# A change to a kernel

A Trainium2 kernel in Tile for eight cores. Each change is traced through the code before it is run; then its result is given, and at the end why.

## The inputs

From the reference program:

~~~python
D_MODEL = 1024
BATCH = 1
SEQ = 1024
DEPTH = 1
CTX_LEN = 256
GRID_W = 64
CHUNK = 2 * GRID_W
ROWS_PER_CHUNK = CHUNK // GRID_W
D_SSM = D_MODEL // 2
SSM_GROUP = 16
N_SSM_GROUPS = D_SSM // SSM_GROUP
SSM_STATE = 64
D_SGU = D_MODEL // 2
N_SGU_GROUPS = 8
SGU_GROUP = D_SGU // N_SGU_GROUPS
D_IN = 2 * D_SSM + 3 * D_SGU + 2 * D_MODEL
DEEPNORM_ALPHA = (2.0 * DEPTH) ** 0.25
DEEPNORM_BETA = (8.0 * DEPTH) ** -0.25
LN_EPS = 1e-6
DT_MIN = 1e-3
DT_MAX = 1e-1
kernel_name = 'hybrid_s5_sgu_parallel_gated_prefix_dit'
~~~

The reference program's inputs, by name, type and shape, before any split over the cores:

~~~text
x: bfloat16 [1, 1024, 1024]
c: bfloat16 [1, 1024]
ctx: bfloat16 [1, 256, 1024]
c_ctx: bfloat16 [1024]
w_mod: bfloat16 [1, 1024, 3072]
b_mod: bfloat16 [1, 3072]
w_in: bfloat16 [1, 1024, 4608]
b_in: bfloat16 [1, 4608]
ssm_lam_re: bfloat16 [1, 2, 32, 64]
ssm_lam_im: bfloat16 [1, 2, 32, 64]
ssm_log_dt: bfloat16 [1, 2, 32]
ssm_b_re: bfloat16 [1, 2, 32, 64, 16]
ssm_b_im: bfloat16 [1, 2, 32, 64, 16]
ssm_c_re: bfloat16 [1, 2, 32, 16, 64]
ssm_c_im: bfloat16 [1, 2, 32, 16, 64]
ssm_d: bfloat16 [1, 512]
glu_w: bfloat16 [1, 512, 512]
glu_b: bfloat16 [1, 512]
sgu_ln_g: bfloat16 [1, 512]
sgu_ln_b: bfloat16 [1, 512]
sgu_w: bfloat16 [1, 8, 128, 128]
sgu_b: bfloat16 [1, 8, 128]
w_branch_a: bfloat16 [1, 512, 1024]
w_branch_b: bfloat16 [1, 512, 1024]
w_out: bfloat16 [1, 1024, 1024]
b_out: bfloat16 [1, 1024]
ln_g: bfloat16 [1, 1024]
ln_b: bfloat16 [1, 1024]
~~~

## The kernel

This version passes the check below. Parts that the changes do not touch are left out, as marked.

~~~python
import math
from concourse import mybir
import concourse.bass as bass
import concourse.masks as masks
from concourse.replica_groups import get_cc_xor_peer_info
ALL = ("core_a", "core_b", "hbm")
ALPHA = 2.0 ** 0.25
EPS = 1e-6
MAGIC = 1.5 * 2.0 ** 23
TWO_PI = 6.283184
AF = mybir.ActivationFunctionType
OP = mybir.AluOpType
BF = mybir.dt.bfloat16
F32 = mybir.dt.float32
def input_shard_spec():
    return {
        "x": (None, ALL, None),
        "ctx": (None, ALL, None),
        "w_mod": (None, None, ALL),
        "b_mod": (None, ALL),
        "sgu_ln_g": (None, ALL),
        "sgu_ln_b": (None, ALL),
        "sgu_w": (None, ALL, None, None),
        "sgu_b": (None, ALL, None),
    }
def kernel(tc, ins, outs):
    nc = tc.nc
    V, S, P, T, SY = nc.vector, nc.scalar, nc.gpsimd, nc.tensor, nc.sync
    GRP = [list(range(8))]
    out = outs[0]
    with tc.sbuf_pool(name="sb", bufs=1) as sb, tc.psum_pool(name="ps", bufs=8) as pp:
        body(tc, ins, out, sb, pp)
def body(tc, ins, out, sb, pp):
    nc = tc.nc
    V, S, P, T, SY = nc.vector, nc.scalar, nc.gpsimd, nc.tensor, nc.sync
    GRP = [list(range(8))]
    cnt = [0]
    def t(shape, dt=BF):
        cnt[0] += 1
        return sb.tile(shape, dt, name=f"t{cnt[0]}")
    def ps():
        return pp.tile([128, 512], F32, name="bank")
    def psb():
        return pp.tile([128, 1024], BF, name="bank")
# ... lines 45 to 48 left out
    YB = t([128, 4, 128])
    ZG = t([128, 16, 128])
    GG = t([128, 4, 128])
    fin = t([128, 8, 1024])
    shared = [modAll[:], uR[:], hT[0][:], hT[1][:], stA[:], YB[:], ZG[:], GG[:], fin[:]]
    with tc.manual_schedule(), tc.collective(replica_groups=GRP, shared_outs=shared, sems=16) as cc:
        slots = list(cc.sems)
        def xchg(dst, src, **kw):
            recv = slots.pop()
            inc = cc.remote_dma_broadcast_einops(dst, src, remote_sem=recv, **kw)
            cc.wait_inc(recv, inc, acquire=[dst])
        x_sb = t([128, 1024])
        c_sb = t([32, 1024])
        c_nat = t([16, 128])
        wmod = t([128, 8, 384])
        bmod = t([1, 384])
        lam = t([8, 2, 2, 64]); ldt = t([128, 8])
        w_in = ins["w_in"][0].rearrange("(k p) n -> p k n", p=128)
        wu = t([128, 8, 512]); wz = t([128, 8, 512])
        B1 = t([128, 8, 16]); B2 = t([128, 8, 16])
        Cn = t([128, 192])
        rows = t([19, 128]); grow = t([8, 128]); borow = t([1, 1024])
        ogB = t([128, 1024]); obB = t([128, 1024])
        wv = t([128, 8, 192]); wg = t([128, 8, 256])
        bvrow = t([1, 192])
        sw_nat = t([128, 128])
        lng = t([128, 64]); lnb = t([128, 64])
        gluw = t([128, 4, 512])
        wo = t([128, 8, 1024])
        b_in = ins["b_in"][:, :]
        r8 = lambda a: a.rearrange("o (k p) -> (o k) p", p=128)
        dmy = t([1, 2], F32)
        V.memset(dmy[:], 0.0)
        wmv = ins["w_mod"][0].rearrange("(k p) n -> p k n", p=128)
        SY.dma_start(out=c_nat[0:8, :], in_=r8(ins["c"][:, :]))
        S.dma_start(out=c_nat[8:16, :], in_=ins["c_ctx"].rearrange("(k p) -> k p", p=128))
        SY.dma_start(out=wmod[:, 0:4], in_=wmv[:, 0:4])
        S.dma_start(out=c_sb[:], in_=ins["ctx"][0])
        S.dma_start(out=x_sb[:], in_=ins["x"][0])
        S.dma_start(out=wmod[:, 4:8], in_=wmv[:, 4:8])
        S.activation(dmy[:, 0:1], dmy[:, 1:2], AF.Tanh)
        pid = SY.partition_id()
        own = lambda key, sfx: ins[key].rearrange("o d (j s) %s -> (o d j) s %s" % (sfx, sfx), s=8)[:, bass.ds(pid, 1)]
        SY.dma_start(out=ldt[:], in_=own("ssm_log_dt", "").rearrange("q s -> s q").broadcast_to([128, 8]))
        for i, key in enumerate(("ssm_lam_re", "ssm_lam_im")):
            SY.dma_start(out=lam[:, i], in_=own(key, "p").broadcast_to([8, 2, 64]))
        SY.dma_start(out=bmod[:], in_=ins["b_mod"][:, :])
        SY.dma_start(out=B1[0:64], in_=own("ssm_b_re", "p c").rearrange("q s p c -> p (q s) c"))
        SY.dma_start(out=B1[64:128], in_=own("ssm_b_im", "p c").rearrange("q s p c -> p (q s) c"))
        SY.dma_start(out=Cn[:, 0:64], in_=own("ssm_c_re", "h p"))
        SY.dma_start(out=Cn[:, 64:128], in_=own("ssm_c_im", "h p"))
        SY.dma_start(out=rows[0:8, :], in_=r8(b_in[:, 0:1024]))
        idb = t([128, 128]); idf = t([128, 128], F32)
        masks.make_identity(nc, idf[:])
        warm = wz[:, 0, :]; V.memset(warm, 0.0)
        nhalf = t([128, 8], F32); V.memset(nhalf[:], -0.5)
        ones = t([1, 128]); V.memset(ones[:], 1.0)
        sg = t([128, 1], F32); nsg = t([128, 1], F32)
        V.memset(sg[0:64, :], -1.0); V.memset(sg[64:128, :], 1.0)
        V.memset(nsg[0:64, :], 1.0); V.memset(nsg[64:128, :], -1.0)
        halfpi = t([128, 1], F32); V.memset(halfpi[:], math.pi / 2)
        n2pi = t([128, 1], F32)
# ... lines 111 to 118 left out
        OO = [t([128, 4, 24, 16]) for _ in range(2)]
# ... lines 120 to 123 left out
        P.memset(OO[1][:, :, 17:24, :], 0.0)
        def dummies(n, src=None):
            pw = ps()
            for _ in range(n):
                if src is None:
                    T.matmul(pw[:], lhsT=wz[:, 0, 0:128], rhs=warm, start=True, stop=True)
                else:
                    T.matmul(pw[:, 0:384], lhsT=src[:, 0, 0:128], rhs=src[:, 0, :], start=True, stop=True)
        dummies(6)
        xh = t([128, 1024]); ysb = t([64, 16, 64]); ch = ysb[0:32].rearrange('p i c -> p (i c)'); cst = t([32, 4], F32)
        ct = t([16, 128], F32); cs = t([16, 128]); sc = t([128, 16])
        stx = t([128, 2, 6], F32); stc = t([32, 2, 6], F32); mvx = t([128, 2], F32); rx = t([128, 1], F32)
        dtb = t([128, 8], F32)
        S.activation(ct[:], c_nat[:], AF.Tanh, scale=0.5)
        V.bn_stats(stc[:, 0], c_sb[:, 0:512])
        V.scalar_tensor_tensor(ct[:], ct[:], 1.0, c_nat[:], OP.add, OP.mult)
        V.bn_stats(stc[:, 1], c_sb[:, 512:1024])
        V.tensor_scalar(cs[:], ct[:], 0.5, None, OP.mult)
        pc = psb()
        T.transpose(pc[:, 0:16], cs[:], idb[0:16, 0:16])
        V.bn_aggr(cst[:, 0:2], stc[:].rearrange("p a b -> p (a b)"))
        V.bn_stats(stx[:, 0], x_sb[:, 0:512])
        V.tensor_copy(sc[:], pc[:, 0:16])
        V.tensor_scalar(cst[:, 2:3], cst[:, 1:2], EPS, None, OP.add)
        V.bn_stats(stx[:, 1], x_sb[:, 512:1024])
        P.tensor_tensor(cst[:, 3:4], cst[:, 2:3], nhalf[0:32, 0:1], OP.pow)
        V.bn_aggr(mvx[:], stx[:].rearrange("p a b -> p (a b)"))
        V.tensor_scalar(ch, c_sb[:], cst[:, 0:1], cst[:, 3:4], OP.subtract, OP.mult)
        V.tensor_scalar(rx[:], mvx[:, 1:2], EPS, None, OP.add)
        P.tensor_tensor(rx[:], rx[:], nhalf[:, 0:1], OP.pow)
        S.activation(dtb[:], ldt[:], AF.Exp)
        pms = [ps() for _ in range(3)]
        for kh in range(2):
            for m in range(3):
                for k in range(4 * kh, 4 * kh + 4):
                    T.matmul(pms[m][:, 0:2], lhsT=wmod[:, k, m * 128:(m + 1) * 128], rhs=sc[:, k::8], start=(k == 0), stop=False)
        for m in range(3):
            T.matmul(pms[m][:, 0:2], lhsT=bmod[:, m * 128:(m + 1) * 128], rhs=ones[:, 0:2], start=False, stop=True)
        mod_s = t([128, 6], F32)
        for m in range(3):
            V.tensor_copy(mod_s[:, 2 * m:2 * m + 2], pms[m][:, 0:2])
        pz = ps()
        for i in range(2):
            T.matmul(pz[:, 8 * i:8 * i + 8], lhsT=lam[:, i].rearrange("q a p -> q (a p)"), rhs=idb[0:8, 0:8], start=True, stop=True)
        zT = t([128, 4, 8], F32)
        zr, psi, lr, li = (zT[:, j, :] for j in range(4))
        rr = t([128, 8], F32)
        sh17 = [128, 8, 17]
        pa = t(sh17, F32); pb = t(sh17, F32); ex = t(sh17, F32); mag = t(sh17, F32)
        sn = t(sh17, F32); co = t(sh17, F32)
        den = t([128, 8], F32); tmp = t([128, 8], F32); tm2 = t([128, 8], F32); nr = t([128, 8], F32)
        fr = t([128, 8], F32); fi = t([128, 8], F32)
        mt17 = Mt[:, 0:17].unsqueeze(1).broadcast_to(sh17)
        V.tensor_copy(zT[:, 2:4, :], pz[:, 0:16].rearrange("p (a b) -> p a b", a=2))
        V.tensor_tensor(zr, lr, dtb[:], OP.mult)
        V.scalar_tensor_tensor(psi, li, 1.0 / (2 * math.pi), dtb[:], OP.mult, OP.mult)
        V.tensor_tensor(ex[:], zr.unsqueeze(2).broadcast_to(sh17), mt17, OP.mult)
        S.activation(mag[:], ex[:], AF.Exp)
        V.tensor_scalar(rr[:], psi, MAGIC, MAGIC, OP.add, OP.subtract)
        V.tensor_scalar(xh[:], x_sb[:], mvx[:, 0:1], rx[:], OP.subtract, OP.mult)
        pxt = [psb(), psb()]; pct = psb()
        pB = ps(); pC = psb()
        for k in range(8):
            T.transpose(pct[:, k * 32:(k + 1) * 32], ch[:, k * 128:(k + 1) * 128], idb[0:32, 0:32])
        for k in range(8):
            T.transpose(pxt[k % 2][:, k // 2 * 128:k // 2 * 128 + 128], xh[:, k * 128:(k + 1) * 128], idb[:])
        xchg(modAll[:], mod_s[:], repeat="R p f -> S p R f")
        modv = modAll[:].rearrange("p r (m v) -> p (r m) v", v=2)
        for kh in range(2):
            P.tensor_copy(wu[:, 4 * kh, 0:1], mod_s[:, 0:1])
            SY.dma_start(out=wu[:, 4 * kh:4 * kh + 4], in_=w_in[:, 4 * kh:4 * kh + 4, 0:512])
        P.tensor_copy(wv[:, 0, 0:1], mod_s[:, 0:1])
        P.tensor_copy(wv[:, 0, 64:65], mod_s[:, 0:1])
        P.tensor_copy(wv[:, 0, 128:129], mod_s[:, 0:1])
        for j in range(3):
            SY.dma_start(out=wv[:, :, 64 * j:64 * j + 64], in_=w_in[:, :, bass.ds(pid * 64 + 1024 + 512 * j, 64)])
        SY.dma_start(out=wg[:], in_=w_in[:, :, bass.ds(pid * 256 + 2560, 256)])
        SY.dma_start(out=rows[15:19, :], in_=ins["ssm_d"][:, :].rearrange("o (j s c) -> (o j) s c", s=8, c=16)[:, bass.ds(pid, 1), :].broadcast_to([4, 8, 16]))
        SY.dma_start(out=rows[8:12, :], in_=r8(ins["glu_b"][:, :]))
        SY.dma_start(out=rows[12:14, :], in_=b_in[:, 2560:4608].rearrange("o (s j n) -> (o j) s n", s=8, j=2)[:, bass.ds(pid, 1), :])
        SY.dma_start(out=rows[14:15, :], in_=ins["sgu_b"][0])
        SY.dma_start(out=bvrow[:].rearrange("o (j n) -> o j n", j=3), in_=b_in[:, 1024:2560].rearrange("o (j n) -> o j n", j=3)[:, :, bass.ds(pid * 64, 64)])
        V.tensor_tensor(psi, psi, rr[:], OP.subtract)
        V.tensor_tensor(den[:], lr, lr, OP.mult)
        V.tensor_tensor(pa[:], psi.unsqueeze(2).broadcast_to(sh17), mt17, OP.mult)
        V.tensor_tensor(tmp[:], li, li, OP.mult)
        V.tensor_scalar(pb[:], pa[:], MAGIC, MAGIC, OP.add, OP.subtract)
        V.tensor_tensor(den[:], den[:], tmp[:], OP.add)
        V.tensor_tensor(pa[:], pa[:], pb[:], OP.subtract)
        V.reciprocal(den[:], den[:])
        sh80 = [128, 8, 80]
        fa = t(sh80, F32); fb = t(sh80, F32); dec = t(sh80, F32)
# ... lines 216 to 226 left out
        Pr = t(sh17, F32); Pi = t(sh17, F32)
        ar, ai = Pr[:, :, 1], Pi[:, :, 1]
        sc1 = t([128, 8, 2], F32)
        Q4 = t([128, 4, 8, 16], F32)
        hx = t([128, 8, 160])
        cx1 = t([128, 8, 32])
        vec = t([128, 8], F32); vech = t([128, 8], F32)
        CC = t([128, 2, 8, 16])
        V.tensor_scalar(B2[:].rearrange("p q c -> p (q c)"), pB[:, 0:128], sg[:], None, OP.mult)
        V.tensor_copy(vec[:], pC[:, 512:520])
        V.tensor_scalar(sc1[:], modv[:, 8:16, :], 1.0, None, OP.add)
        V.tensor_tensor(Pr[:], mag[:], co[:], OP.mult)
        V.tensor_tensor(Pi[:], mag[:], sn[:], OP.mult)
        V.tensor_tensor(cx1[:], pct[:, 0:256].rearrange("p (k t) -> p k t", k=8), sc1[:, :, 1:2].broadcast_to([128, 8, 32]), OP.mult)
        fsteps = [lambda: V.tensor_scalar(nr[:], ar, 1.0, None, OP.subtract),
                  lambda: V.tensor_tensor(tmp[:], ai, li, OP.mult),
                  lambda: V.tensor_tensor(fi[:], ai, lr, OP.mult),
                  lambda: V.tensor_tensor(fr[:], nr[:], lr, OP.mult),
                  lambda: V.tensor_tensor(tm2[:], nr[:], li, OP.mult),
                  lambda: V.tensor_tensor(fr[:], fr[:], tmp[:], OP.add),
                  lambda: V.tensor_tensor(fi[:], fi[:], tm2[:], OP.subtract),
                  lambda: V.tensor_tensor(fr[:], fr[:], den[:], OP.mult),
                  lambda: V.tensor_tensor(fi[:], fi[:], den[:], OP.mult)]
        hd = lambda k: (hx[:, k, 0:128], pxt[k % 2][:, k // 2 * 128:k // 2 * 128 + 128])
        for k in (1, 3, 5, 7):
            o, i_ = hd(k)
            S.activation(o, i_, AF.Identity, scale=sc1[:, k, 0:1], bias=modv[:, k, 0:1])
        for n, k in enumerate((0, 2, 4, 6)):
            o, i_ = hd(k)
            V.tensor_scalar(o, i_, sc1[:, k, 0:1], modv[:, k, 0:1], OP.mult, OP.add)
            if n == 0:
                V.tensor_tensor(hx[:, :, 128:160], cx1[:], modv[:, 0:8, 1:2].broadcast_to([128, 8, 32]), OP.add)
            for f_ in fsteps[2 * n:2 * n + 2]:
                f_()
        fsteps[8]()
        frb = fr[:].unsqueeze(2).broadcast_to([128, 8, 16]); fib = fi[:].unsqueeze(2).broadcast_to([128, 8, 16])
        Qr = t([128, 8, 16], F32); Qi = t([128, 8, 16], F32)
        V.tensor_tensor(Q4[:, 0], Pr[:, :, 0:16], frb, OP.mult)
        V.tensor_tensor(Q4[:, 1], Pi[:, :, 0:16], fib, OP.mult)
        V.tensor_tensor(Q4[:, 2], Pi[:, :, 0:16], frb, OP.mult)
        V.tensor_tensor(Qr[:], Q4[:, 0], Q4[:, 1], OP.subtract)
        V.tensor_tensor(Q4[:, 3], Pr[:, :, 0:16], fib, OP.mult)
        V.tensor_tensor(Qi[:], Q4[:, 2], Q4[:, 3], OP.add)
        V.tensor_scalar(vech, vec[:], 0.5, None, OP.mult)
        V.tensor_scalar(CC[:, 0].rearrange("p q h -> p (q h)"), pC[:, 0:128], nsg[:], None, OP.mult)
        V.tensor_scalar(CC[:, 1].rearrange("p q h -> p (q h)"), pC[:, 128:256], -1.0, None, OP.mult)
        GT = [t([128, 4, 16, 16]) for _ in range(2)]
        gx = t([128, 2, 2, 4, 17, 16]); gt2 = t([128, 4, 17, 16])
        def widen(ev, s_, cr, ci, n):
            sh = [128, 4, n, 16]
            for i, c_ in enumerate((cr, ci)):
                o, i_ = gx[:, s_, i, :, 0:n, :], c_.unsqueeze(3).broadcast_to(sh)
                if ev is S:
                    S.activation(o, i_, AF.Identity)
                else:
                    ev.tensor_copy(o, i_)
        def outer(s_, dst, w1, w2, n):
            sh = [128, 4, n, 16]
            V.tensor_tensor(dst, gx[:, s_, 0, :, 0:n, :], w1.unsqueeze(2).broadcast_to(sh), OP.mult)
            V.tensor_tensor(gt2[:, :, 0:n, :], gx[:, s_, 1, :, 0:n, :], w2.unsqueeze(2).broadcast_to(sh), OP.mult)
            V.tensor_tensor(dst, dst, gt2[:, :, 0:n, :], OP.add)
        qsl = [slice(0, 4), slice(4, 8)]
        rvG = [slice(15, None, -1), slice(0, 16)]
        rvO = [slice(0, 17), slice(16, None, -1)]
        ood = [OO[0][:, :, 7:24, :], OO[1][:, :, 0:17, :]]
        OF, OR = OO
        GL = t([128, 8, 2, 192])
# ... lines 294 to 313 left out
        SY.dma_start(out=wz[:], in_=w_in[:, :, 512:1024])
        SY.dma_start(out=sw_nat[:], in_=ins["sgu_w"][0, 0])
        SY.dma_start(out=lng[:], in_=ins["sgu_ln_g"][:, :].broadcast_to([128, 64]))
        SY.dma_start(out=lnb[:], in_=ins["sgu_ln_b"][:, :].broadcast_to([128, 64]))
        SY.dma_start(out=borow[:], in_=ins["b_out"][:, :])
        SY.dma_start(out=gluw[:], in_=ins["glu_w"][0].rearrange("(j p) n -> p j n", p=128))
        SY.dma_start(out=ogB[:], in_=ins["ln_g"][:, :].broadcast_to([128, 1024]))
        SY.dma_start(out=obB[:], in_=ins["ln_b"][:, :].broadcast_to([128, 1024]))
# ... lines 322 to 325 left out
        P.memset(dec[:, :, 0:1], 0.0)
        def relayout(g, ev):
            pr_ = ps()
            for i in range(8):
                T.matmul(pr_[:, 0:160], lhsT=sel[:, 112 - 16 * i:240 - 16 * i], rhs=uRv[:, :, g, i, :], start=(i == 0), stop=(i == 7))
            pv_ = pr_[:, 0:160].rearrange("p (r n) -> p r n", n=20)
            dsts = ((ut[:, g, :, 16:80], 0, 16, 8), (ut[:, g, :, 0:16], 16, 20, 2), (ut[:, g, :, 80:96], 16, 20, 2))
            for dst, lo, hi, n in dsts:
                o, i_ = dst.rearrange("p a (r n) -> p a r n", n=n), pv_[:, :, lo:hi].rearrange("p r (a n) -> p a r n", a=2)
                if ev is V:
                    V.tensor_copy(o, i_)
                else:
                    S.activation(o, i_, AF.Identity)
        def glt(d):
            pg = psb()
            for g in range(4):
                for a in range(2):
                    s_ = (g * 2 + a) * 128
                    T.transpose(pg[:, s_:s_ + 128], GT[d][:, g, 8 * a:8 * a + 8, :].rearrange("p i c -> p (i c)"), idb[:])
            pgv = pg[:].rearrange("p (g a s) -> p g a s", g=4, a=2)
            S.activation(GL[:, qsl[d], :, 0:128], pgv, AF.Identity)
            S.activation(GL[:, qsl[d], :, 128:192], pgv[:, :, :, 0:64], AF.Identity)
        widen(S, 1, Qr[:, qsl[1], rvG[1]], Qi[:, qsl[1], rvG[1]], 16)
        outer(0, GT[0][:], B1[:, qsl[0], :], B2[:, qsl[0], :], 16)
        outer(1, GT[1][:], B1[:, qsl[1], :], B2[:, qsl[1], :], 16)
        widen(P, 0, Pr[:, qsl[0], rvO[0]], Pi[:, qsl[0], rvO[0]], 17)
        widen(P, 1, Pr[:, qsl[1], rvO[1]], Pi[:, qsl[1], rvO[1]], 17)
        dummies(8, wmod)
        relayout(0, V); relayout(1, V); relayout(2, S); relayout(3, V)
        glt(0)
        S.activation(fb[:], fa[:], AF.Abs)
        S.activation(rotn[:], fa[:], AF.Sin, scale=n2pi[:])
        S.activation(cosT[:], fb[:], AF.Sin, scale=-TWO_PI, bias=halfpi[:])
        wst = t(sh80); wt2 = t(sh80); hp = t(sh80)
        HH = [t([128, 4, 64]) for _ in range(2)]
        h1 = wt2[:, :, 0:64]; h2 = t([128, 8, 64])
        pvs = [None, None]
        def states(d):
            pvs[d] = [ps(), ps()]
            for w_, off in ((0, 0), (1, 64)):
                for g in range(4):
                    for a in range(2):
                        rhs = ut[:, g, a, 0:80] if d == 0 else ut[:, g, a, 95:15:-1]
                        T.matmul(pvs[d][w_][:, 80 * g:80 * g + 80], lhsT=GL[:, 4 * d + g, a, off:off + 128], rhs=rhs, start=(a == 0), stop=(a == 1))
# ... lines 370 to 380 left out
        def sgu_in(kp):
            pw = ps()
            for k2 in range(2):
                tk = 2 * kp + k2
                o = pw[:, 192 * k2:192 * k2 + 192]
                for k in range(8):
                    T.matmul(o, lhsT=hT[k // 4][:, tk, k % 4, :], rhs=wv[:, k, :], start=(k == 0), stop=False)
                T.matmul(o, lhsT=ones[:, 0:128], rhs=bvrow[:], start=False, stop=True)
            return pw
        def sgu_act(kp, pw):
            pv = pw[:, 0:384].rearrange("p (k n) -> p k n", k=2)
            ks = slice(2 * kp, 2 * kp + 2)
            S.activation(guv[:, ks, :], pv[:, :, 0:128], AF.Gelu_apprx_tanh)
            S.activation(tz[:, ks, :], pv[:, :, 128:192], AF.Tanh, scale=0.5)
        def sgu_dve(kp, pw):
            pv = pw[:, 0:384].rearrange("p (k n) -> p k n", k=2)
            ks = slice(2 * kp, 2 * kp + 2)
            for k2 in range(2):
                V.bn_stats(st[:, 2 * kp + k2, :], guv[:, 2 * kp + k2, 64:128])
            V.scalar_tensor_tensor(uz[:, ks, :], tz[:, ks, :], 1.0, pv[:, :, 128:192], OP.add, OP.mult)
        def gates(j, hf):
            pg = ps()
            for k in range(8):
                T.matmul(pg[:], lhsT=wg[:, k, 128 * j:128 * j + 128], rhs=hT[k // 4][:, 4 * hf:4 * hf + 4, k % 4, :], start=(k == 0), stop=(k == 7))
            S.activation(tg[:, j, 512 * hf:512 * hf + 512], pg[:], AF.Tanh, scale=0.5, bias=vech2[:, 12 + j:13 + j])
        KK = t([128, 4, 3, 128])
        TT = t([16, 4, 240])
        g4 = lambda a: a.rearrange("p (g n) -> p g n", g=4)
        states(0)
        S.activation(dmy[:, 0:1], dmy[:, 1:2], AF.Gelu_apprx_tanh)
        glt(1)
        pw0 = sgu_in(0)
        states(1)
        fl = lambda a: a.rearrange("p a b -> p (a b)")
        outer(0, ood[0], CC[:, 0, qsl[0], :], CC[:, 1, qsl[0], :], 17)
        outer(1, ood[1], CC[:, 0, qsl[1], :], CC[:, 1, qsl[1], :], 17)
        for d in range(2):
            qs = qsl[d]
            pvw = [pvs[d][w_][:, 0:320].rearrange("p (g n) -> p g n", g=4) for w_ in range(2)]
            V.tensor_tensor(wst[:, qs], pvw[0], cosT[:, qs], OP.mult)
            V.tensor_tensor(wt2[:, qs], pvw[1], rotn[:, qs], OP.mult)
            V.tensor_tensor(wst[:, qs], wst[:, qs], wt2[:, qs], OP.add)
            V.tensor_tensor_scan(fl(hp[:, qs]), fl(dec[:, qs]), fl(wst[:, qs]), 0.0, OP.mult, OP.add)
            P.tensor_tensor(h1[:, qs], hp[:, qs, 15:79], cosT[:, qs, 15:79], OP.mult)
# ... lines 425 to 438 left out
        for g in range(4):
            T.matmul(pk1[:, 128 * g:128 * g + 128], lhsT=GT[0][:, g, 8:16, :], rhs=OF[:, g, 8:16, :], start=True, stop=True)
        S.activation(KK[:, :, 2, :], g4(pk1[:]), AF.Identity)
        pk2 = ps()
        for i in range(8):
            T.matmul(pk2[:], lhsT=sel[:, 112 - 16 * i:240 - 16 * i], rhs=TT[:, :, 112 - 16 * i:240 - 16 * i], start=(i == 0), stop=(i == 7))
        S.activation(KK[:, :, 1, :], g4(pk2[:]), AF.Identity)
        sgu_act(0, pw0)
        pw1 = sgu_in(1)
        sgu_act(1, pw1)
        pw2 = sgu_in(2)
        sgu_act(2, pw2)
        for d in range(2):
            ph_ = ps()
            qs = qsl[d]
            T.matmul(ph_[:, 0:256], lhsT=perm[:], rhs=hp[:, qs, 15:79], start=True, stop=True)
            V.tensor_tensor(h2[:, qs], ph_[:, 0:256].rearrange("p (g n) -> p g n", g=4), rotn[:, qs, 15:79], OP.mult)
            V.tensor_tensor(HH[d][:] if d == 0 else HH[d][:, :, ::-1], h1[:, qs], h2[:, qs], OP.subtract)
        sgu_dve(0, pw0)
        sgu_dve(1, pw1)
        pw3 = sgu_in(3)
        swT = t([128, 128])
        g_sb = t([64, 1024])
        gv = g_sb[:].rearrange("p (n a i) -> p a i n", a=2, i=8)
        for gp in range(2):
            py = ps()
            for g2 in range(2):
                g = gp * 2 + g2
# ... lines 467 to 484 left out
                T.transpose(pyt[0:64, 64 * i:64 * i + 64], ysb[:, 8 * a + i, :], idb[0:64, 0:64])
            S.activation(gv[:, a], pyt[0:64, 0:512].rearrange("p (i n) -> p i n", i=8), AF.Gelu_apprx_tanh)
        xchg(GG[:], g_sb[:], rearrange="R (j c) (S t) -> S (R c) j t", sizes=dict(c=16, S=8))
        sgu_dve(2, pw2)
        sgu_act(3, pw3)
        sgu_dve(3, pw3)
        xchg(stA[:], st[:].rearrange("p k s -> p (k s)"), repeat="R p f -> S p R f")
        S.activation(swT[:], pq[:, 0:128], AF.Identity)
        V.tensor_copy(grow[:], pgt[0:8, 0:128])
        wov = ins["w_out"][0].rearrange("(k p) n -> p k n", p=128)
        tz2 = t([128, 4, 128]); sz = t([128, 4, 128])
        pz2 = [ps(), ps()]
        for j in range(4):
            pj = pz2[j % 2][:, 128 * (j // 2):128 * (j // 2) + 128]
# ... lines 499 to 506 left out
        for q in range(4):
            SY.dma_start(out=wo[:, 2 * q:2 * q + 2], in_=wov[:, 2 * q:2 * q + 2])
        V.scalar_tensor_tensor(sz[:], tz2[:], 1.0, sz[:], OP.add, OP.mult)
        V.tensor_tensor(uz[:], uz[:], guv[:, :, 0:64], OP.mult)
        gates(0, 0)
        sel8 = t([8, 8, 128])
        P.tensor_copy(sel8[:], idb[0:8, 0:8].unsqueeze(2).broadcast_to([8, 8, 128]))
        stv = stA[:].rearrange("p r (k s) -> p k r s", s=6)
        mvv = t([128, 8, 2], F32)
# ... lines 516 to 529 left out
        for k in range(8):
            V.tensor_scalar(vn[:, k, :], guv[:, k, 64:128], mvv[:, k, 0:1], rv[:, k:k + 1], OP.subtract, OP.mult)
        V.tensor_tensor(vn[:], vn[:], lng[:].unsqueeze(1).broadcast_to([128, 8, 64]), OP.mult)
        V.tensor_tensor(vn[:], vn[:], lnb[:].unsqueeze(1).broadcast_to([128, 8, 64]), OP.add)
        gates(0, 1)
        pvm = ps()
        T.matmul(pvm[:], lhsT=swT[:], rhs=vn[:], start=True, stop=True)
        yb = t([128, 8, 64])
        V.scalar_tensor_tensor(yb[:].rearrange("p k c -> p (k c)"), pvm[:], vec2[:, 14:15], uz[:].rearrange("p k c -> p (k c)"), OP.add, OP.mult)
        for jo in range(4):
            V.scalar_tensor_tensor(ya[:, jo, :], th[:, jo, :], 1.0, ya[:, jo, :], OP.add, OP.mult)
        gB = t([128, 1024], F32)
        for hf in range(2):
# ... lines 543 to 549 left out
        ybT = xh[0:64, :]
        V.tensor_copy(ybT, pyb[0:64, :])
        xchg(YB[:], ybT, rearrange="R (j c) (S t) -> S (R c) j t", sizes=dict(c=16, S=8))
        gates(1, 0); gates(1, 1)
        xchg(ZG[:], tg[:], rearrange="R p e (S t) -> S p (R e) t", sizes=dict(S=8))
        m4 = hx[:, :, 0:128]; ma = guv
        r4 = lambda a: a.rearrange("p (r t) -> p r t", r=4)
        pas, pbs = [], []
        for hf in range(2):
            pa_ = ps(); pas.append(pa_)
            for r in range(4):
                for j in range(4):
                    T.matmul(pa_[:, 128 * r:128 * r + 128], lhsT=wa[:, j, 512 * hf + 128 * r:512 * hf + 128 * r + 128], rhs=ya[:, j, :], start=(j == 0), stop=(j == 3))
        for hf in range(2):
# ... lines 564 to 567 left out
        for hf in range(2):
            hs = slice(4 * hf, 4 * hf + 4)
            V.scalar_tensor_tensor(ma[:, hs, :], ZG[:, hs, :], 1.0, r4(pas[hf][:]), OP.add, OP.mult)
            V.scalar_tensor_tensor(m4[:, hs, :], ZG[:, 8 + 4 * hf:12 + 4 * hf, :], 1.0, r4(pbs[hf][:]), OP.add, OP.mult)
            V.tensor_tensor(m4[:, hs, :], m4[:, hs, :], ma[:, hs, :], OP.add)
        z = t([128, 1024], F32)
        st2 = t([128, 2, 6], F32)
        four = t([1, 128]); V.memset(four[:], 4.0)
        pos = [ps(), ps()]
        for hf in range(2):
            sl = slice(512 * hf, 512 * hf + 512)
            T.matmul(pos[hf][:], lhsT=four[:], rhs=borow[:, sl], start=True, stop=False)
            for k in range(8):
                T.matmul(pos[hf][:], lhsT=m4[:, k, :], rhs=wo[:, k, sl], start=False, stop=(k == 7))
        for hf in range(2):
            sl = slice(512 * hf, 512 * hf + 512)
            V.tensor_tensor(gB[:, sl], pos[hf][:], gB[:, sl], OP.mult)
            V.scalar_tensor_tensor(z[:, sl], x_sb[:, sl], ALPHA, gB[:, sl], OP.mult, OP.add)
            V.bn_stats(st2[:, hf], z[:, sl])
        mvz = t([128, 2], F32); rz = t([128, 1], F32)
        V.bn_aggr(mvz[:], st2[:].rearrange("p a b -> p (a b)"))
        V.tensor_scalar(rz[:], mvz[:, 1:2], EPS, None, OP.add)
        P.tensor_tensor(rz[:], rz[:], nhalf[:, 0:1], OP.pow)
        o_sb = xh
        for hf in range(2):
            sl = slice(512 * hf, 512 * hf + 512)
            V.scalar_tensor_tensor(z[:, sl], z[:, sl], mvz[:, 0:1], ogB[:, sl], OP.subtract, OP.mult)
        for hf in range(2):
            sl = slice(512 * hf, 512 * hf + 512)
            V.scalar_tensor_tensor(o_sb[:, sl], z[:, sl], rz[:], obB[:, sl], OP.mult, OP.add)
        fslots = [slots.pop() for _ in range(8)]
        for arm in tc.SwitchCoreId([mybir.EngineType.Pool], n=128):
            me = arm.logical % 8
            p = get_cc_xor_peer_info(arm.logical, me)
            cc.remote_dma(fin[:, me, :], o_sb[:], remote_sem=fslots[me], pid=p.peer_pid, routing_id=p.peer_routing_id, dma_engine_mask=p.peer_dma_mask)
            if me == 0:
                for x_ in range(8):
                    q = get_cc_xor_peer_info(arm.logical, x_)
                    cc.wait_inc(fslots[x_], bin(q.peer_dma_mask).count("1"), acquire=[fin[:, x_, :]])
        with tc.If(nc.partition_id() == 0):
            for r in range(8):
                (SY if r % 2 == 0 else S).dma_start(out=out[0, 128 * r:128 * r + 128, :], in_=fin[:, r, :])
~~~

## The check

Each version is built for the chip and then run in the instruction-level simulator with its race detector on. The run must end, and the outputs must be finite and agree with the reference within bounds. A version can fail by a data race, a semaphore race, a deadlock, NaN or inf, wrong values, a read of memory that it has not written, or a refusal by the build. The simulator fills memory that was never written with NaN and refuses most reads of bytes that still belong to an earlier tile. Tile gives a tile its slot at its first write; tiles of one tag take their slots in the order in which the code first writes them, while other ready work may be reordered; a deadlock over slots is found when the kernel is built.

## Change 1, to the kernel above

~~~diff
--- before.py
+++ after.py
@@ -51,7 +51,7 @@
     GG = t([128, 4, 128])
     fin = t([128, 8, 1024])
     shared = [modAll[:], uR[:], hT[0][:], hT[1][:], stA[:], YB[:], ZG[:], GG[:], fin[:]]
-    with tc.manual_schedule(), tc.collective(replica_groups=GRP, shared_outs=shared, sems=16) as cc:
+    with tc.manual_schedule(), tc.collective(replica_groups=GRP, shared_outs=shared, sems=24) as cc:
         slots = list(cc.sems)
         def xchg(dst, src, **kw):
             recv = slots.pop()
@@ -70,7 +70,7 @@
         rows = t([19, 128]); grow = t([8, 128]); borow = t([1, 1024])
         ogB = t([128, 1024]); obB = t([128, 1024])
         wv = t([128, 8, 192]); wg = t([128, 8, 256])
-        bvrow = t([1, 192])
+        bvrow = t([128, 192])
         sw_nat = t([128, 128])
         lng = t([128, 64]); lnb = t([128, 64])
         gluw = t([128, 4, 512])
@@ -93,6 +93,7 @@
         for i, key in enumerate(("ssm_lam_re", "ssm_lam_im")):
             SY.dma_start(out=lam[:, i], in_=own(key, "p").broadcast_to([8, 2, 64]))
         SY.dma_start(out=bmod[:], in_=ins["b_mod"][:, :])
+        SY.dma_start(out=wu[:, 0:4], in_=w_in[:, 0:4, 0:512])
         SY.dma_start(out=B1[0:64], in_=own("ssm_b_re", "p c").rearrange("q s p c -> p (q s) c"))
         SY.dma_start(out=B1[64:128], in_=own("ssm_b_im", "p c").rearrange("q s p c -> p (q s) c"))
         SY.dma_start(out=Cn[:, 0:64], in_=own("ssm_c_re", "h p"))
@@ -103,6 +104,9 @@
         warm = wz[:, 0, :]; V.memset(warm, 0.0)
         nhalf = t([128, 8], F32); V.memset(nhalf[:], -0.5)
         ones = t([1, 128]); V.memset(ones[:], 1.0)
+        four = t([1, 128]); V.memset(four[:], 4.0)
+        row0 = t([128, 128]); P.memset(row0[:], 0.0); P.memset(row0[0:1, :], 1.0)
+        P.memset(bvrow[:], 0.0)
         sg = t([128, 1], F32); nsg = t([128, 1], F32)
         V.memset(sg[0:64, :], -1.0); V.memset(sg[64:128, :], 1.0)
         V.memset(nsg[0:64, :], 1.0); V.memset(nsg[64:128, :], -1.0)
@@ -135,23 +139,23 @@
         stx = t([128, 2, 6], F32); stc = t([32, 2, 6], F32); mvx = t([128, 2], F32); rx = t([128, 1], F32)
         dtb = t([128, 8], F32)
         S.activation(ct[:], c_nat[:], AF.Tanh, scale=0.5)
+        V.scalar_tensor_tensor(ct[:], ct[:], 1.0, c_nat[:], OP.add, OP.mult)
         V.bn_stats(stc[:, 0], c_sb[:, 0:512])
-        V.scalar_tensor_tensor(ct[:], ct[:], 1.0, c_nat[:], OP.add, OP.mult)
-        V.bn_stats(stc[:, 1], c_sb[:, 512:1024])
         V.tensor_scalar(cs[:], ct[:], 0.5, None, OP.mult)
         pc = psb()
         T.transpose(pc[:, 0:16], cs[:], idb[0:16, 0:16])
+        V.bn_stats(stc[:, 1], c_sb[:, 512:1024])
+        V.tensor_copy(sc[:], pc[:, 0:16])
         V.bn_aggr(cst[:, 0:2], stc[:].rearrange("p a b -> p (a b)"))
         V.bn_stats(stx[:, 0], x_sb[:, 0:512])
-        V.tensor_copy(sc[:], pc[:, 0:16])
         V.tensor_scalar(cst[:, 2:3], cst[:, 1:2], EPS, None, OP.add)
+        P.tensor_tensor(cst[:, 3:4], cst[:, 2:3], nhalf[0:32, 0:1], OP.pow)
         V.bn_stats(stx[:, 1], x_sb[:, 512:1024])
-        P.tensor_tensor(cst[:, 3:4], cst[:, 2:3], nhalf[0:32, 0:1], OP.pow)
         V.bn_aggr(mvx[:], stx[:].rearrange("p a b -> p (a b)"))
-        V.tensor_scalar(ch, c_sb[:], cst[:, 0:1], cst[:, 3:4], OP.subtract, OP.mult)
         V.tensor_scalar(rx[:], mvx[:, 1:2], EPS, None, OP.add)
         P.tensor_tensor(rx[:], rx[:], nhalf[:, 0:1], OP.pow)
         S.activation(dtb[:], ldt[:], AF.Exp)
+        V.tensor_scalar(ch, c_sb[:], cst[:, 0:1], cst[:, 3:4], OP.subtract, OP.mult)
         pms = [ps() for _ in range(3)]
         for kh in range(2):
             for m in range(3):
@@ -161,7 +165,7 @@
             T.matmul(pms[m][:, 0:2], lhsT=bmod[:, m * 128:(m + 1) * 128], rhs=ones[:, 0:2], start=False, stop=True)
         mod_s = t([128, 6], F32)
         for m in range(3):
-            V.tensor_copy(mod_s[:, 2 * m:2 * m + 2], pms[m][:, 0:2])
+            S.activation(mod_s[:, 2 * m:2 * m + 2], pms[m][:, 0:2], AF.Identity)
         pz = ps()
         for i in range(2):
             T.matmul(pz[:, 8 * i:8 * i + 8], lhsT=lam[:, i].rearrange("q a p -> q (a p)"), rhs=idb[0:8, 0:8], start=True, stop=True)
@@ -180,6 +184,7 @@
         V.tensor_tensor(ex[:], zr.unsqueeze(2).broadcast_to(sh17), mt17, OP.mult)
         S.activation(mag[:], ex[:], AF.Exp)
         V.tensor_scalar(rr[:], psi, MAGIC, MAGIC, OP.add, OP.subtract)
+        V.tensor_tensor(psi, psi, rr[:], OP.subtract)
         V.tensor_scalar(xh[:], x_sb[:], mvx[:, 0:1], rx[:], OP.subtract, OP.mult)
         pxt = [psb(), psb()]; pct = psb()
         pB = ps(); pC = psb()
@@ -189,9 +194,8 @@
             T.transpose(pxt[k % 2][:, k // 2 * 128:k // 2 * 128 + 128], xh[:, k * 128:(k + 1) * 128], idb[:])
         xchg(modAll[:], mod_s[:], repeat="R p f -> S p R f")
         modv = modAll[:].rearrange("p r (m v) -> p (r m) v", v=2)
-        for kh in range(2):
-            P.tensor_copy(wu[:, 4 * kh, 0:1], mod_s[:, 0:1])
-            SY.dma_start(out=wu[:, 4 * kh:4 * kh + 4], in_=w_in[:, 4 * kh:4 * kh + 4, 0:512])
+        P.tensor_copy(wu[:, 4, 0:1], mod_s[:, 0:1])
+        SY.dma_start(out=wu[:, 4:8], in_=w_in[:, 4:8, 0:512])
         P.tensor_copy(wv[:, 0, 0:1], mod_s[:, 0:1])
         P.tensor_copy(wv[:, 0, 64:65], mod_s[:, 0:1])
         P.tensor_copy(wv[:, 0, 128:129], mod_s[:, 0:1])
@@ -202,10 +206,9 @@
         SY.dma_start(out=rows[8:12, :], in_=r8(ins["glu_b"][:, :]))
         SY.dma_start(out=rows[12:14, :], in_=b_in[:, 2560:4608].rearrange("o (s j n) -> (o j) s n", s=8, j=2)[:, bass.ds(pid, 1), :])
         SY.dma_start(out=rows[14:15, :], in_=ins["sgu_b"][0])
-        SY.dma_start(out=bvrow[:].rearrange("o (j n) -> o j n", j=3), in_=b_in[:, 1024:2560].rearrange("o (j n) -> o j n", j=3)[:, :, bass.ds(pid * 64, 64)])
-        V.tensor_tensor(psi, psi, rr[:], OP.subtract)
+        SY.dma_start(out=bvrow[0:1].rearrange("o (j n) -> o j n", j=3), in_=b_in[:, 1024:2560].rearrange("o (j n) -> o j n", j=3)[:, :, bass.ds(pid * 64, 64)])
+        V.tensor_tensor(pa[:], psi.unsqueeze(2).broadcast_to(sh17), mt17, OP.mult)
         V.tensor_tensor(den[:], lr, lr, OP.mult)
-        V.tensor_tensor(pa[:], psi.unsqueeze(2).broadcast_to(sh17), mt17, OP.mult)
         V.tensor_tensor(tmp[:], li, li, OP.mult)
         V.tensor_scalar(pb[:], pa[:], MAGIC, MAGIC, OP.add, OP.subtract)
         V.tensor_tensor(den[:], den[:], tmp[:], OP.add)
@@ -232,33 +235,33 @@
         cx1 = t([128, 8, 32])
         vec = t([128, 8], F32); vech = t([128, 8], F32)
         CC = t([128, 2, 8, 16])
-        V.tensor_scalar(B2[:].rearrange("p q c -> p (q c)"), pB[:, 0:128], sg[:], None, OP.mult)
-        V.tensor_copy(vec[:], pC[:, 512:520])
+        S.activation(B2[:].rearrange("p q c -> p (q c)"), pB[:, 0:128], AF.Identity, scale=sg[:])
+        S.activation(vec[:], pC[:, 512:520], AF.Identity)
+        S.activation(CC[:, 0].rearrange("p q h -> p (q h)"), pC[:, 0:128], AF.Identity, scale=nsg[:])
+        S.activation(CC[:, 1].rearrange("p q h -> p (q h)"), pC[:, 128:256], AF.Identity, scale=-1.0)
+        S.activation(vech[:], pC[:, 512:520], AF.Identity, scale=0.5)
+        hd = lambda k: (hx[:, k, 0:128], pxt[k % 2][:, k // 2 * 128:k // 2 * 128 + 128])
         V.tensor_scalar(sc1[:], modv[:, 8:16, :], 1.0, None, OP.add)
-        V.tensor_tensor(Pr[:], mag[:], co[:], OP.mult)
-        V.tensor_tensor(Pi[:], mag[:], sn[:], OP.mult)
-        V.tensor_tensor(cx1[:], pct[:, 0:256].rearrange("p (k t) -> p k t", k=8), sc1[:, :, 1:2].broadcast_to([128, 8, 32]), OP.mult)
-        fsteps = [lambda: V.tensor_scalar(nr[:], ar, 1.0, None, OP.subtract),
-                  lambda: V.tensor_tensor(tmp[:], ai, li, OP.mult),
-                  lambda: V.tensor_tensor(fi[:], ai, lr, OP.mult),
-                  lambda: V.tensor_tensor(fr[:], nr[:], lr, OP.mult),
-                  lambda: V.tensor_tensor(tm2[:], nr[:], li, OP.mult),
-                  lambda: V.tensor_tensor(fr[:], fr[:], tmp[:], OP.add),
-                  lambda: V.tensor_tensor(fi[:], fi[:], tm2[:], OP.subtract),
-                  lambda: V.tensor_tensor(fr[:], fr[:], den[:], OP.mult),
-                  lambda: V.tensor_tensor(fi[:], fi[:], den[:], OP.mult)]
-        hd = lambda k: (hx[:, k, 0:128], pxt[k % 2][:, k // 2 * 128:k // 2 * 128 + 128])
-        for k in (1, 3, 5, 7):
+        for k in (1, 3, 5):
             o, i_ = hd(k)
             S.activation(o, i_, AF.Identity, scale=sc1[:, k, 0:1], bias=modv[:, k, 0:1])
-        for n, k in enumerate((0, 2, 4, 6)):
+        V.tensor_tensor(cx1[:], pct[:, 0:256].rearrange("p (k t) -> p k t", k=8), sc1[:, :, 1:2].broadcast_to([128, 8, 32]), OP.mult)
+        for n, k in enumerate((0, 2, 4, 6, 7)):
             o, i_ = hd(k)
             V.tensor_scalar(o, i_, sc1[:, k, 0:1], modv[:, k, 0:1], OP.mult, OP.add)
             if n == 0:
                 V.tensor_tensor(hx[:, :, 128:160], cx1[:], modv[:, 0:8, 1:2].broadcast_to([128, 8, 32]), OP.add)
-            for f_ in fsteps[2 * n:2 * n + 2]:
-                f_()
-        fsteps[8]()
+        V.tensor_tensor(Pr[:], mag[:], co[:], OP.mult)
+        V.tensor_tensor(Pi[:], mag[:], sn[:], OP.mult)
+        V.tensor_scalar(nr[:], ar, 1.0, None, OP.subtract)
+        V.tensor_tensor(tmp[:], ai, li, OP.mult)
+        V.tensor_tensor(fi[:], ai, lr, OP.mult)
+        V.tensor_tensor(fr[:], nr[:], lr, OP.mult)
+        V.tensor_tensor(tm2[:], nr[:], li, OP.mult)
+        V.tensor_tensor(fr[:], fr[:], tmp[:], OP.add)
+        V.tensor_tensor(fi[:], fi[:], tm2[:], OP.subtract)
+        V.tensor_tensor(fr[:], fr[:], den[:], OP.mult)
+        V.tensor_tensor(fi[:], fi[:], den[:], OP.mult)
         frb = fr[:].unsqueeze(2).broadcast_to([128, 8, 16]); fib = fi[:].unsqueeze(2).broadcast_to([128, 8, 16])
         Qr = t([128, 8, 16], F32); Qi = t([128, 8, 16], F32)
         V.tensor_tensor(Q4[:, 0], Pr[:, :, 0:16], frb, OP.mult)
@@ -267,9 +270,6 @@
         V.tensor_tensor(Qr[:], Q4[:, 0], Q4[:, 1], OP.subtract)
         V.tensor_tensor(Q4[:, 3], Pr[:, :, 0:16], fib, OP.mult)
         V.tensor_tensor(Qi[:], Q4[:, 2], Q4[:, 3], OP.add)
-        V.tensor_scalar(vech, vec[:], 0.5, None, OP.mult)
-        V.tensor_scalar(CC[:, 0].rearrange("p q h -> p (q h)"), pC[:, 0:128], nsg[:], None, OP.mult)
-        V.tensor_scalar(CC[:, 1].rearrange("p q h -> p (q h)"), pC[:, 128:256], -1.0, None, OP.mult)
         GT = [t([128, 4, 16, 16]) for _ in range(2)]
         gx = t([128, 2, 2, 4, 17, 16]); gt2 = t([128, 4, 17, 16])
         def widen(ev, s_, cr, ci, n):
@@ -348,11 +348,14 @@
         widen(S, 1, Qr[:, qsl[1], rvG[1]], Qi[:, qsl[1], rvG[1]], 16)
         outer(0, GT[0][:], B1[:, qsl[0], :], B2[:, qsl[0], :], 16)
         outer(1, GT[1][:], B1[:, qsl[1], :], B2[:, qsl[1], :], 16)
+        outer(0, ood[0], CC[:, 0, qsl[0], :], CC[:, 1, qsl[0], :], 17)
+        outer(1, ood[1], CC[:, 0, qsl[1], :], CC[:, 1, qsl[1], :], 17)
         widen(P, 0, Pr[:, qsl[0], rvO[0]], Pi[:, qsl[0], rvO[0]], 17)
         widen(P, 1, Pr[:, qsl[1], rvO[1]], Pi[:, qsl[1], rvO[1]], 17)
         dummies(8, wmod)
-        relayout(0, V); relayout(1, V); relayout(2, S); relayout(3, V)
+        relayout(0, S); relayout(1, S); relayout(2, S); relayout(3, S)
         glt(0)
+        dummies(6, wmod)
         S.activation(fb[:], fa[:], AF.Abs)
         S.activation(rotn[:], fa[:], AF.Sin, scale=n2pi[:])
         S.activation(cosT[:], fb[:], AF.Sin, scale=-TWO_PI, bias=halfpi[:])
@@ -385,7 +388,7 @@
                 o = pw[:, 192 * k2:192 * k2 + 192]
                 for k in range(8):
                     T.matmul(o, lhsT=hT[k // 4][:, tk, k % 4, :], rhs=wv[:, k, :], start=(k == 0), stop=False)
-                T.matmul(o, lhsT=ones[:, 0:128], rhs=bvrow[:], start=False, stop=True)
+                T.matmul(o, lhsT=row0[:], rhs=bvrow[:], start=False, stop=True)
             return pw
         def sgu_act(kp, pw):
             pv = pw[:, 0:384].rearrange("p (k n) -> p k n", k=2)
@@ -407,13 +410,10 @@
         TT = t([16, 4, 240])
         g4 = lambda a: a.rearrange("p (g n) -> p g n", g=4)
         states(0)
+        glt(1)
+        states(1)
         S.activation(dmy[:, 0:1], dmy[:, 1:2], AF.Gelu_apprx_tanh)
-        glt(1)
-        pw0 = sgu_in(0)
-        states(1)
         fl = lambda a: a.rearrange("p a b -> p (a b)")
-        outer(0, ood[0], CC[:, 0, qsl[0], :], CC[:, 1, qsl[0], :], 17)
-        outer(1, ood[1], CC[:, 0, qsl[1], :], CC[:, 1, qsl[1], :], 17)
         for d in range(2):
             qs = qsl[d]
             pvw = [pvs[d][w_][:, 0:320].rearrange("p (g n) -> p g n", g=4) for w_ in range(2)]
@@ -443,11 +443,8 @@
         for i in range(8):
             T.matmul(pk2[:], lhsT=sel[:, 112 - 16 * i:240 - 16 * i], rhs=TT[:, :, 112 - 16 * i:240 - 16 * i], start=(i == 0), stop=(i == 7))
         S.activation(KK[:, :, 1, :], g4(pk2[:]), AF.Identity)
+        pw0 = sgu_in(0)
         sgu_act(0, pw0)
-        pw1 = sgu_in(1)
-        sgu_act(1, pw1)
-        pw2 = sgu_in(2)
-        sgu_act(2, pw2)
         for d in range(2):
             ph_ = ps()
             qs = qsl[d]
@@ -455,8 +452,6 @@
             V.tensor_tensor(h2[:, qs], ph_[:, 0:256].rearrange("p (g n) -> p g n", g=4), rotn[:, qs, 15:79], OP.mult)
             V.tensor_tensor(HH[d][:] if d == 0 else HH[d][:, :, ::-1], h1[:, qs], h2[:, qs], OP.subtract)
         sgu_dve(0, pw0)
-        sgu_dve(1, pw1)
-        pw3 = sgu_in(3)
         swT = t([128, 128])
         g_sb = t([64, 1024])
         gv = g_sb[:].rearrange("p (n a i) -> p a i n", a=2, i=8)
@@ -485,9 +480,10 @@
                 T.transpose(pyt[0:64, 64 * i:64 * i + 64], ysb[:, 8 * a + i, :], idb[0:64, 0:64])
             S.activation(gv[:, a], pyt[0:64, 0:512].rearrange("p (i n) -> p i n", i=8), AF.Gelu_apprx_tanh)
         xchg(GG[:], g_sb[:], rearrange="R (j c) (S t) -> S (R c) j t", sizes=dict(c=16, S=8))
-        sgu_dve(2, pw2)
-        sgu_act(3, pw3)
-        sgu_dve(3, pw3)
+        for kp in range(1, 4):
+            pw0 = sgu_in(kp)
+            sgu_act(kp, pw0)
+            sgu_dve(kp, pw0)
         xchg(stA[:], st[:].rearrange("p k s -> p (k s)"), repeat="R p f -> S p R f")
         S.activation(swT[:], pq[:, 0:128], AF.Identity)
         V.tensor_copy(grow[:], pgt[0:8, 0:128])
@@ -508,7 +504,6 @@
             SY.dma_start(out=wo[:, 2 * q:2 * q + 2], in_=wov[:, 2 * q:2 * q + 2])
         V.scalar_tensor_tensor(sz[:], tz2[:], 1.0, sz[:], OP.add, OP.mult)
         V.tensor_tensor(uz[:], uz[:], guv[:, :, 0:64], OP.mult)
-        gates(0, 0)
         sel8 = t([8, 8, 128])
         P.tensor_copy(sel8[:], idb[0:8, 0:8].unsqueeze(2).broadcast_to([8, 8, 128]))
         stv = stA[:].rearrange("p r (k s) -> p k r s", s=6)
@@ -531,7 +526,7 @@
             V.tensor_scalar(vn[:, k, :], guv[:, k, 64:128], mvv[:, k, 0:1], rv[:, k:k + 1], OP.subtract, OP.mult)
         V.tensor_tensor(vn[:], vn[:], lng[:].unsqueeze(1).broadcast_to([128, 8, 64]), OP.mult)
         V.tensor_tensor(vn[:], vn[:], lnb[:].unsqueeze(1).broadcast_to([128, 8, 64]), OP.add)
-        gates(0, 1)
+        gates(0, 0); gates(0, 1); gates(1, 0)
         pvm = ps()
         T.matmul(pvm[:], lhsT=swT[:], rhs=vn[:], start=True, stop=True)
         yb = t([128, 8, 64])
@@ -550,7 +545,7 @@
         ybT = xh[0:64, :]
         V.tensor_copy(ybT, pyb[0:64, :])
         xchg(YB[:], ybT, rearrange="R (j c) (S t) -> S (R c) j t", sizes=dict(c=16, S=8))
-        gates(1, 0); gates(1, 1)
+        gates(1, 1)
         xchg(ZG[:], tg[:], rearrange="R p e (S t) -> S p (R e) t", sizes=dict(S=8))
         m4 = hx[:, :, 0:128]; ma = guv
         r4 = lambda a: a.rearrange("p (r t) -> p r t", r=4)
@@ -571,39 +566,42 @@
             V.scalar_tensor_tensor(m4[:, hs, :], ZG[:, 8 + 4 * hf:12 + 4 * hf, :], 1.0, r4(pbs[hf][:]), OP.add, OP.mult)
             V.tensor_tensor(m4[:, hs, :], m4[:, hs, :], ma[:, hs, :], OP.add)
         z = t([128, 1024], F32)
-        st2 = t([128, 2, 6], F32)
-        four = t([1, 128]); V.memset(four[:], 4.0)
-        pos = [ps(), ps()]
-        for hf in range(2):
-            sl = slice(512 * hf, 512 * hf + 512)
-            T.matmul(pos[hf][:], lhsT=four[:], rhs=borow[:, sl], start=True, stop=False)
+        st2 = t([128, 4, 6], F32)
+        parts = (slice(0, 512), slice(512, 768), slice(768, 1024))
+        pos = [ps() for _ in parts]
+        for sl, po in zip(parts, pos):
+            o = po[:, 0:sl.stop - sl.start]
+            T.matmul(o, lhsT=four[:], rhs=borow[:, sl], start=True, stop=False)
             for k in range(8):
-                T.matmul(pos[hf][:], lhsT=m4[:, k, :], rhs=wo[:, k, sl], start=False, stop=(k == 7))
-        for hf in range(2):
-            sl = slice(512 * hf, 512 * hf + 512)
-            V.tensor_tensor(gB[:, sl], pos[hf][:], gB[:, sl], OP.mult)
+                T.matmul(o, lhsT=m4[:, k, :], rhs=wo[:, k, sl], start=False, stop=(k == 7))
+        for sl, po in zip(parts, pos):
+            V.tensor_tensor(gB[:, sl], po[:, 0:sl.stop - sl.start], gB[:, sl], OP.mult)
             V.scalar_tensor_tensor(z[:, sl], x_sb[:, sl], ALPHA, gB[:, sl], OP.mult, OP.add)
-            V.bn_stats(st2[:, hf], z[:, sl])
+            for q in range(sl.start // 256, sl.stop // 256):
+                V.bn_stats(st2[:, q], z[:, 256 * q:256 * q + 256])
         mvz = t([128, 2], F32); rz = t([128, 1], F32)
         V.bn_aggr(mvz[:], st2[:].rearrange("p a b -> p (a b)"))
         V.tensor_scalar(rz[:], mvz[:, 1:2], EPS, None, OP.add)
         P.tensor_tensor(rz[:], rz[:], nhalf[:, 0:1], OP.pow)
         o_sb = xh
+        fslots = [[slots.pop() for _ in range(8)] for _ in range(2)]
         for hf in range(2):
             sl = slice(512 * hf, 512 * hf + 512)
             V.scalar_tensor_tensor(z[:, sl], z[:, sl], mvz[:, 0:1], ogB[:, sl], OP.subtract, OP.mult)
-        for hf in range(2):
-            sl = slice(512 * hf, 512 * hf + 512)
             V.scalar_tensor_tensor(o_sb[:, sl], z[:, sl], rz[:], obB[:, sl], OP.mult, OP.add)
-        fslots = [slots.pop() for _ in range(8)]
         for arm in tc.SwitchCoreId([mybir.EngineType.Pool], n=128):
             me = arm.logical % 8
             p = get_cc_xor_peer_info(arm.logical, me)
-            cc.remote_dma(fin[:, me, :], o_sb[:], remote_sem=fslots[me], pid=p.peer_pid, routing_id=p.peer_routing_id, dma_engine_mask=p.peer_dma_mask)
+            for hf in range(2):
+                sl = slice(512 * hf, 512 * hf + 512)
+                cc.remote_dma(fin[:, me, sl], o_sb[:, sl], remote_sem=fslots[hf][me], pid=p.peer_pid, routing_id=p.peer_routing_id, dma_engine_mask=p.peer_dma_mask)
             if me == 0:
-                for x_ in range(8):
-                    q = get_cc_xor_peer_info(arm.logical, x_)
-                    cc.wait_inc(fslots[x_], bin(q.peer_dma_mask).count("1"), acquire=[fin[:, x_, :]])
+                for hf in range(2):
+                    for x_ in range(8):
+                        q = get_cc_xor_peer_info(arm.logical, x_)
+                        cc.wait_inc(fslots[hf][x_], bin(q.peer_dma_mask).count("1"), acquire=[fin[:, x_, 512 * hf:512 * hf + 512]])
         with tc.If(nc.partition_id() == 0):
-            for r in range(8):
-                (SY if r % 2 == 0 else S).dma_start(out=out[0, 128 * r:128 * r + 128, :], in_=fin[:, r, :])
+            for hf in range(2):
+                sl = slice(512 * hf, 512 * hf + 512)
+                for r in range(8):
+                    (SY if r % 2 == 0 else S).dma_start(out=out[0, 128 * r:128 * r + 128, sl], in_=fin[:, r, sl])
~~~

### Trace

1. The diff, hunk by hunk.
   - `sems=24` replaces 16; `bvrow` becomes `[128, 192]`.
   - The load of `wu[:, 0:4]` moves early; `four`, `row0` and a zeroed `bvrow` are set up early.
   - LN and condition instructions on V are reordered (`ct`, `cs`, `sc`, `cst`, `ch`).
   - The `mod_s` copies go from V to S.
   - The `psi` subtraction moves up; the gated `wu` load keeps only `4:8`; the `bvrow` DMA goes to row 0.
   - `B2`, `vec`, `CC` and `vech` go to S; the `hx` chunks are redistributed; `fsteps` become straight-line code.
   - The two `outer(.., ood[..], ..., 17)` calls move above the two `widen(P, ...)` calls.
   - All four `relayout` calls go to S; `dummies(6, wmod)` is added.
   - The bias matmul uses `row0`; `glt`, `states`, `sgu_in` and `gates` are reordered.
   - The tail has three PSUM parts, `st2` with four records, and two remote halves with 16 semaphores.

2. Semaphores. Do 24 suffice? Each `xchg` pops one. The shared list has `modAll`, `uR`, `hT[0]`, `hT[1]`, `stA`, `YB`, `ZG`, `GG`: eight exchanged buffers besides `fin`. The old final used 8, and 8 + 8 = 16 equals the old constant. The new final pops 2 × 8, and 8 + 16 = 24. The list is exhausted exactly. Each `fslots[hf][x_]` has one sender and one wait, with its own acquire range of 512 columns.

3. Early loads. `wu[:, 0:4]` is written by a DMA with no earlier writer; `wu[:, 4, 0:1]` is copied by P before the DMA that covers `4:8`. The regions are disjoint and together cover all 8. `mod_s` is written by three S activations, columns 0:2, 2:4 and 4:6, before P reads `mod_s[:, 0:1]`.

4. The bias through `row0`. Is the contraction right? `row0` is zero except partition 0, which is 1.0, and `bvrow` is zero except row 0, loaded later. K = 128, M = 128, N = 192, so row 0 adds the bias to every token; the 127 other rows give 0 × 0. Both tiles are fully written by P, the DMA then overwriting row 0. Finite and right.

5. Reordered statistics. `ct` is scaled before `stc[:, 0]`; they are independent. `stc[:, 1]` precedes `bn_aggr`; `cst[:, 3:4]` is written by P before `ch` reads it. `psi` is reduced by `rr` before `pa`. Nothing reads a later value here.

6. S instead of V. ScalarE may read PSUM and takes `[128,1]` scale operands, so `scale=sg[:]` and `scale=nsg[:]` are legal. `vech` is half of `pC[:, 512:520]`, the same number as before up to the rounding of the source. `hx`: S does 1, 3, 5; V does 0, 2, 4, 6, 7; eight chunks covered. `cx1` is formed before its `n == 0` use. The `fr`/`fi` chain keeps the dependency order: `nr`, `tmp`, `fi`, `fr`, `tm2`, then the combinations.

7. The moved `outer` calls. New text in order:
   `widen(S, 1, Qr[:, qsl[1], rvG[1]], Qi[...], 16)`,
   `outer(0, GT[0][:], ..., 16)`, `outer(1, GT[1][:], ..., 16)`,
   `outer(0, ood[0], CC..., 17)`, `outer(1, ood[1], CC..., 17)`,
   and only then `widen(P, 0, Pr..., 17)` and `widen(P, 1, Pr..., 17)`.
   Who has written `gx` when the two new `outer` calls run? `outer` reads `gx[:, s_, 0, :, 0:n, :]` with n = 17, so indices 0 to 16. The printed earlier writer for `s_ = 1` is `widen(S, 1, ..., 16)`, which writes `gx[:, 1, i, :, 0:16, :]`, indices 0 to 15. Index 16 has no printed writer yet.

8. Could the P widen still come first? Dependencies come from the traced order. At the `outer` call the later `widen(P, ...)` has not been traced, so the P write becomes a write-after-read behind the V read, not a source for it. P must wait for V. The old order put the P widens first, so index 16 was filled there.

9. By hand, `s_ = 1`: the instruction `V.tensor_tensor(dst, gx[:, 1, 0, :, 0:17, :], w1..., OP.mult)` covers 4 × 17 × 16 = 1088 elements per partition. Of these 4 × 16 = 64 lie at index 16, in bytes that `t([128, 2, 2, 4, 17, 16])` allocated but nobody wrote. `s_ = 0` has the same extent; its Q widen is in the left-out lines, where `GT[0]` needs only n = 16, so nothing printed there supplies index 16. Lines 294-313 and 322-325 are not shown; a fill of that row has no use in the old order, where the 17-wide widen wrote all of it.

10. What would remain if the row were filled? Indices 0 to 15 would still hold widened `Qr`, `Qi` in the `rvG` order instead of `Pr`, `Pi` in `rvO` order, so `OO` would be built from the wrong factors, and `pk1` reads `OF[:, g, 8:16, :]`. The result would be finite but wrong. That is the fallback after the unwritten read.

11. Remaining places. `relayout` on S takes the `else` branch, with PSUM read and SBUF write. `gates(1, 0)` before `pvm` writes `tg[:, 1, 0:512]`, which precedes the `ZG` exchange. In the tail `parts` are 512, 256 and 256 wide, each within a bank; `st2` indices are 0, 1, 2, 3, all covering 256 columns, so `bn_aggr` sees equal counts. `pas` and `pbs` appear to hold four banks and `pos` three: seven of eight.

12. Forecast. Semaphore count, bias, tail and loads close. The 17-wide `outer` over a `gx` written 16 wide is met on every schedule, since the only printed writer of index 16 is traced after the read. The first symptom is expected to be the read of never-written bytes of `gx`. NaN spreading into `OO` is how it would show if it is only noticed downstream, and wrong values follow only if a hidden line fills the row.

Verdict before the run: it reads memory that it has not written, or goes out of bounds (chance of passing: 3 in 100).

### Result

The version read memory that it had not written, or went out of bounds.

~~~text
concourse.bass_interp.WorkerFailure: Worker process crashed during simulation: 1 (exit code 1), 2 (exit code 1), 3 (exit code 1), 4 (exit code 1), 5 (exit code 1), 6 (exit code 1), 7 (exit code 1), 8 (exit code 1)
Worker 1 raised RuntimeError: Attempt to read data for sbuf tensor t93_405 (id: 98) accessed memory that's partially uninitialized
(The other workers' errors are in this exception's `raised`, and on stderr.)
~~~

## Trying a fix

Step 7 found the fault. The message's sbuf tensor t93_405, reported as partially uninitialized, is likely gx, whose number rests on left-out tiles. The 17-wide ood calls need both P widens traced first; moving only those calls below the widens also replaces the Q factors named in step 10.

~~~diff
--- before.py
+++ after.py
@@ -349,8 +349,8 @@
         outer(0, GT[0][:], B1[:, qsl[0], :], B2[:, qsl[0], :], 16)
         outer(1, GT[1][:], B1[:, qsl[1], :], B2[:, qsl[1], :], 16)
+        widen(P, 0, Pr[:, qsl[0], rvO[0]], Pi[:, qsl[0], rvO[0]], 17)
+        widen(P, 1, Pr[:, qsl[1], rvO[1]], Pi[:, qsl[1], rvO[1]], 17)
         outer(0, ood[0], CC[:, 0, qsl[0], :], CC[:, 1, qsl[0], :], 17)
         outer(1, ood[1], CC[:, 0, qsl[1], :], CC[:, 1, qsl[1], :], 17)
-        widen(P, 0, Pr[:, qsl[0], rvO[0]], Pi[:, qsl[0], rvO[0]], 17)
-        widen(P, 1, Pr[:, qsl[1], rvO[1]], Pi[:, qsl[1], rvO[1]], 17)
         dummies(8, wmod)
         relayout(0, S); relayout(1, S); relayout(2, S); relayout(3, S)
~~~

Each P widen waits for the GT products and fills indices 0 to 16; each ood product then waits for that fill, and the waits form no cycle. CC is written earlier, and no tile or semaphore is added. The remaining risk is a fault the crash hid: in the regrouped bias matmul, the later sgu_in calls, the three output parts or the two remote halves. Those read as sound, so passing is likely. Chance of passing: 85 in 100.

The patched version passed the check.

The passing run confirms the order of widens and `ood` products in the simulator; it was not run on a chip. The patch cures the fault. It gives up only the `ood` products' place ahead of the P widens, and they stay far earlier than in the first kernel. That the tile was `gx` was a guess over left-out tiles, which the run supports. No hunk was tested alone.

## Why change 1 failed

The rule that decides the case is that a reader takes what was traced before it. A P write traced after the V read must wait for that read and cannot supply it. That rule comes from the language's dependency tracking. In the first kernel the widens stood before `glt(0)` and the `ood` calls came after `states(1)`.

A chip would be harmed: by the code, the reverse half of `OO` would be built from `Qr`, `Qi` values in `rvG` order in place of `Pr`, `Pi` in `rvO` order, plus whatever bytes index 16 holds (not run).

The trace in hindsight. The forecast before the first run was right. Steps 7 to 9 decided it, and step 9's 1088 and 64 recount correctly. Step 10's wrong factors are the same fault's other face, and the patched version lacks them.

The pass of the patched version shows that, in the simulator, the semaphores, the `row0` bias, the S evacuations and the three-part tail hold together. Step 2 leaned on left-out lines for exchanges that are not printed, and step 9 for the `s_ = 0` fill; step 11's bank count was hedged ("appear").

To carry over. When calls that share a scratch tile are reordered, check for each reader that the fill of its own width and values is traced before it, and after the last reader of the previous fill.
